# A change to a kernel

A Trainium2 kernel in Tile for eight cores. Each change is traced through the code before it is run; then its result is given, and at the end why.

## The reference

~~~python
import jax, jax.numpy as jnp
from jax import lax
import numpy as np
D_MODEL = 2048
BATCH = 1
SEQ = 256
DEPTH = 1
D_MIX = D_MODEL
D_CONF = D_MIX // 2
D_SC = D_MIX - D_CONF
CONF_KERNEL = 31
SC_KERNEL = 3
D_IN_PROJ = 2 * D_CONF + 3 * D_SC
PEER_HEADS = 8
N_KEYS = 128
N_EXPERTS = N_KEYS * N_KEYS
D_KEY = 256
D_HALF = D_KEY // 2
TOPK_HALF = 16
TOPK = 16
TOKEN_BLOCK = 128
LN_EPS = 1e-5
DEEPNORM_ALPHA = (2.0 * DEPTH) ** 0.25
DEEPNORM_BETA = (8.0 * DEPTH) ** -0.25
kernel_name = 'hybrid_conformer_shortconv_peer_layer'
def layer_norm(x, g, b):
    xf = x.astype(jnp.float32)
    mu = jnp.mean(xf, axis=-1, keepdims=True)
    var = jnp.mean(jnp.square(xf - mu), axis=-1, keepdims=True)
    y = (xf - mu) * lax.rsqrt(var + LN_EPS) * g.astype(jnp.float32) + b.astype(jnp.float32)
    return y.astype(x.dtype)
def causal_depthwise_conv(x, w, b):
    k, c = w.shape
    y = lax.conv_general_dilated(
        x, w[:, None, :].astype(x.dtype), window_strides=(1,), padding=[(k - 1, 0)],
        dimension_numbers=('NWC', 'WIO', 'NWC'), feature_group_count=c)
    return y + b
def peer_block(x_tok, w_q, sub_keys, peer_u, peer_v):
    t = x_tok.shape[0]
    q = (x_tok @ w_q).reshape(t, PEER_HEADS, 2, D_HALF)
    s = jnp.einsum('thpc,hpnc->thpn', q, sub_keys).astype(jnp.float32)
    s1, i1 = lax.top_k(s[:, :, 0], TOPK_HALF)
    s2, i2 = lax.top_k(s[:, :, 1], TOPK_HALF)
    cand = (s1[..., :, None] + s2[..., None, :]).reshape(t, PEER_HEADS, TOPK_HALF * TOPK_HALF)
    top_s, ci = lax.top_k(cand, TOPK)
    e1 = jnp.take_along_axis(i1, ci // TOPK_HALF, axis=-1)
    e2 = jnp.take_along_axis(i2, ci % TOPK_HALF, axis=-1)
    experts = e1 * N_KEYS + e2
    g = jax.nn.softmax(top_s, axis=-1)
    u_sel = peer_u[experts]
    act = jax.nn.gelu(jnp.einsum('td,thkd->thk', x_tok, u_sel), approximate=False)
    coef = act * g.astype(act.dtype)
    v_sel = peer_v[experts]
    return jnp.einsum('thk,thkd->td', coef, v_sel)
def setup_float32(seed: int = 0) -> dict:
    key = jax.random.key(0)
    ks = jax.random.split(key, 20)
    f32 = jnp.float32
    L = DEPTH
    def nrm(k, shape, scale):
        return jax.random.normal(k, shape, f32) * scale
    return {
        'x': jax.random.normal(ks[0], (BATCH, SEQ, D_MODEL), f32),
        'w_in': nrm(ks[1], (L, D_MODEL, D_IN_PROJ), D_MODEL ** -0.5),
        'b_in': nrm(ks[2], (L, D_IN_PROJ), 0.02),
        'conf_conv_w': nrm(ks[3], (L, CONF_KERNEL, D_CONF), CONF_KERNEL ** -0.5),
        'conf_conv_b': nrm(ks[4], (L, D_CONF), 0.02),
        'conf_ln_g': 1.0 + nrm(ks[5], (L, D_CONF), 0.02),
        'conf_ln_b': nrm(ks[6], (L, D_CONF), 0.02),
        'sc_conv_w': nrm(ks[7], (L, SC_KERNEL, D_SC), SC_KERNEL ** -0.5),
        'sc_conv_b': nrm(ks[8], (L, D_SC), 0.02),
        'w_out': nrm(ks[9], (L, D_MIX, D_MODEL), D_MIX ** -0.5 * DEEPNORM_BETA),
        'b_out': nrm(ks[10], (L, D_MODEL), 0.02),
        'ln1_g': 1.0 + nrm(ks[11], (L, D_MODEL), 0.02),
        'ln1_b': nrm(ks[12], (L, D_MODEL), 0.02),
        'w_q': nrm(ks[13], (L, D_MODEL, PEER_HEADS * D_KEY), D_MODEL ** -0.5),
        'sub_keys': nrm(ks[14], (L, PEER_HEADS, 2, N_KEYS, D_HALF), D_HALF ** -0.5),
        'peer_u': nrm(ks[15], (L, N_EXPERTS, D_MODEL), D_MODEL ** -0.5),
        'peer_v': nrm(ks[16], (L, N_EXPERTS, D_MODEL), DEEPNORM_BETA),
        'ln2_g': 1.0 + nrm(ks[17], (L, D_MODEL), 0.02),
        'ln2_b': nrm(ks[18], (L, D_MODEL), 0.02),
    }
def reference_float32(x, w_in, b_in, conf_conv_w, conf_conv_b, conf_ln_g, conf_ln_b,
              sc_conv_w, sc_conv_b, w_out, b_out, ln1_g, ln1_b,
              w_q, sub_keys, peer_u, peer_v, ln2_g, ln2_b):
    splits = [D_CONF, 2 * D_CONF, 2 * D_CONF + D_SC, 2 * D_CONF + 2 * D_SC]
    for l in range(DEPTH):
        h = x @ w_in[l] + b_in[l]
        a_val, a_gate, sc_b, sc_c, sc_h = jnp.split(h, splits, axis=-1)
        a = a_val * jax.nn.sigmoid(a_gate)
        a = causal_depthwise_conv(a, conf_conv_w[l], conf_conv_b[l])
        a = jax.nn.silu(layer_norm(a, conf_ln_g[l], conf_ln_b[l]))
        s = sc_b * causal_depthwise_conv(sc_c * sc_h, sc_conv_w[l], sc_conv_b[l])
        y = jnp.concatenate([a, s], axis=-1) @ w_out[l] + b_out[l]
        x = layer_norm(DEEPNORM_ALPHA * x + y, ln1_g[l], ln1_b[l])
        x_blocks = x.reshape(-1, TOKEN_BLOCK, D_MODEL)
        wq_l, sk_l, u_l, v_l = w_q[l], sub_keys[l], peer_u[l], peer_v[l]
        f = lax.map(lambda xb: peer_block(xb, wq_l, sk_l, u_l, v_l), x_blocks)
        f = f.reshape(x.shape)
        x = layer_norm(DEEPNORM_ALPHA * x + f, ln2_g[l], ln2_b[l])
    return x
_drawn_inputs = setup_float32
def setup_float32(seed=0):
    import zlib
    import numpy as np
    out = dict(_drawn_inputs(seed))
    spreads = {}
    factors = {'conf_ln_g': 2.901, 'conf_ln_b': 3.508, 'sc_conv_b': 2.734, 'ln2_g': 2.826, 'ln2_b': 2.842}
    for name, (base, spread) in spreads.items():
        noise = np.random.default_rng([zlib.crc32(name.encode()), seed]).standard_normal(out[name].shape)
        drawn = base * np.exp(spread * noise) if base else spread * noise
        out[name] = __import__('jax').numpy.asarray(drawn.astype(out[name].dtype))
    for name, factor in factors.items():
        out[name] = (out[name] * factor).astype(out[name].dtype)
    return out
def setup_inputs():
    return {k: jnp.asarray(v).astype(jnp.bfloat16) for k, v in setup_float32(0).items()}
def reference(**inputs):
    out = reference_float32(**{k: v.astype(jnp.float32) for k, v in inputs.items()})
    return jax.tree.map(lambda v: v.astype(jnp.bfloat16), out)
~~~

## The kernel

This version passes the check below. Lines that stand in the diff are not repeated here, as marked.

~~~python
import numpy as np
import ml_dtypes
import concourse.bass as bass
import concourse.tile as tile
from concourse import mybir
BF = mybir.dt.bfloat16
F16 = mybir.dt.float16
F32 = mybir.dt.float32
U32 = mybir.dt.uint32
AF = mybir.ActivationFunctionType
OP = mybir.AluOpType
AX = mybir.AxisListType
GROUPS = [list(range(8))]
ALL = ("core_a", "core_b", "hbm")
ALPHA = 2.0 ** 0.25
EPS = 1e-5
NEG = -3.0e38
def input_shard_spec():
    return {
        "conf_conv_w": (None, None, ALL),
        "conf_conv_b": (None, ALL),
        "sc_conv_w": (None, None, ALL),
        "sc_conv_b": (None, ALL),
        "w_out": (None, None, ALL),
        "b_out": (None, ALL),
        "w_q": (None, None, ALL),
        "sub_keys": (None, ALL, None, None, None),
        "peer_u": (None, ALL, None),
        "peer_v": (None, ALL, None),
    }
def _constants():
# ... lines 32 to 45 stand in the diff
    out = outs[0]
    pid = nc.partition_id()
    pidv = nc.vector.partition_id()
    const_d = nc.inline_tensor(_constants())
    E = mybir.EngineType
    from contextlib import ExitStack
# ... lines 52 to 57 stand in the diff
        st.enter_context(tc.manual_schedule(engines={E.PE, E.Activation, E.DVE, E.SP, E.Pool}))
        def gate(dma, trigger):
            tc.add_manual_dep(dma.ins, trigger.ins.name, mybir.DependencyInfo(mybir.DependencyClass.Sync, mybir.DependencyReason.DATA), reason="send first")
        cst = per.tile([128, 256], BF, name="cst")
        selm = per.tile([128, 1152], BF, name="selm")
        identb = cst[:, 0:128]
        iota = cst[:, 128:256]
# ... lines 65 to 71 stand in the diff
        vecbT = per.tile([128, 48], F32, name="vecbT")
        keysT = per.tile([128, 2, 128], BF, name="keysT")
        r_mine = per.tile([128, 520], F16, name="r_mine")
# ... lines 75 to 82 stand in the diff
        ph1 = p1.__enter__()
        x_sb = ph1.tile([128, 2, 2048], BF, name="x_sb")
        xT = ph1.tile([128, 16, 256], BF, name="xT")
        win = ph1.tile([128, 5, 16, 128], BF, name="win")
        wout = ph1.tile([128, 16, 256], BF, name="wout")
        wq = ph1.tile([128, 16, 256], BF, name="wq")
        diag = ph1.tile([128, 34, 128], BF, name="diag")
        glu = ph1.tile([128, 288], F16, name="glu")
        scp = ph1.tile([128, 258], F16, name="scp")
        sg = ph1.tile([128, 256], F32, name="sg")
        cc_sb = ph1.tile([128, 256], F32, name="cc_sb")
        cs_sb = ph1.tile([128, 256], F32, name="cs_sb")
        sq = ph1.tile([128, 2, 256], BF, name="sq")
        a_mine = ph1.tile([128, 264], F16, name="a_mine")
        s_mine = ph1.tile([128, 256], F16, name="s_mine")
        a_all = ph1.tile([128, 8, 264], F16, name="a_all")
        s_all = ph1.tile([128, 8, 256], F16, name="s_all")
        a_n = ph1.tile([128, 8, 256], F16, name="a_n")
        yT = ph1.tile([128, 8, 256], F16, name="yT")
        keys = ph1.tile([128, 2, 128], BF, name="keys")
        r_all = ph1.tile([128, 8, 520], F16, name="r_all")
        xres = ph1.tile([128, 2, 256], F32, name="xres")
        dum = per.tile([128, 8], F32, name="dum")
        x = ins["x"]
# ... lines 107 to 113 stand in the diff
        nc.vector.memset(vec[:], 0.0)
        nc.vector.memset(vecb[:], 0.0)
        nc.vector.memset(dum[:], 0.0)
        nc.scalar.dma_start(out=cst[:], in_=const_d[:, 0:256])
# ... lines 118 to 134 stand in the diff
        nc.gpsimd.dma_start(out=vecb[32:48, :], in_=ins["ln1_b"][0].rearrange("(a c) -> a c", c=128))
        nc.gpsimd.dma_start(out=keys[:], in_=ins["sub_keys"][0, 0].rearrange("h n c -> n h c"))
        nc.scalar.activation(dum[:, 0:1], dum[:, 1:2], AF.Sigmoid)
        nc.vector.tensor_copy(ident16[:], identb)
        nc.vector.memset(ones16[:], 1.0)
        mhalf = per.tile([128, 2], F32, name="mhalf")
        nc.vector.memset(mhalf[:], -0.5)
        nc.vector.memset(glu[:, 0:30], 0.0)
        nc.vector.memset(scp[:, 0:2], 0.0)
        def x_transpose(tt, h):
            pt = pst.tile([128, 8, 128], BF, name="pt")
            for k in range(8):
                nc.tensor.transpose(pt[:, k], x_sb[:, tt, (h * 8 + k) * 128:(h * 8 + k + 1) * 128], identb)
            dst = xT[:, h * 8:(h + 1) * 8, tt * 128:(tt + 1) * 128]
            if h == 0:
                nc.vector.tensor_copy(dst, pt[:])
            else:
                nc.scalar.copy(dst, pt[:])
        x_transpose(0, 0)
        x_transpose(0, 1)
        x_transpose(1, 0)
        x_transpose(1, 1)
        pv = pst.tile([128, 128], BF, name="pt")
        nc.tensor.transpose(pv[:], vec[:], identb)
        nc.vector.tensor_copy(vecT[:], pv[:, 0:48])
        def col(i):
            return vecT[:, i:i + 1]
# ... lines 162 to 168 stand in the diff
                hp[s] = psm.tile([128, 256], F32, name="mm")
            for k in range(lo, hi):
                nc.tensor.matmul(hp[s][:], lhsT=win[:, s, k, :], rhs=xT[:, k, :], start=(k == 0), stop=(k == 15))
        in_proj(1)
        nc.scalar.activation(sg[:], hp[1][:], AF.Sigmoid, bias=col(1))
        in_proj(0)
        nc.vector.scalar_tensor_tensor(glu[:, 30:286], hp[0][:], col(0), sg[:], OP.add, OP.mult)
        nc.scalar.activation(dum[:, 0:1], dum[:, 1:2], AF.Silu)
        pv2 = pst.tile([128, 128], BF, name="pt")
        nc.tensor.transpose(pv2[:], vecb[:], identb)
        nc.vector.tensor_copy(vecbT[:], pv2[:, 0:48])
        pk = pst.tile([128, 2, 128], BF, name="pt")
        for h in range(2):
            nc.tensor.transpose(pk[:, h], keys[:, h], identb)
        nc.vector.tensor_copy(keysT[:], pk[:])
        for k in range(3):
            nc.vector.tensor_scalar(diag[:, 31 + k], identb, col(37 + k), None, OP.mult)
        pc = psm.tile([128, 256], F32, name="mm")
        for k in range(31):
            nc.tensor.matmul(pc[:], lhsT=diag[:, k], rhs=glu[:, k:k + 256], start=(k == 0), stop=(k == 30))
        nc.scalar.activation(sq[:, 0], pc[:], AF.Square, bias=col(36))
        nc.vector.tensor_scalar(a_mine[:, 0:256], pc[:], col(36), None, OP.add)
        def send_stats(dst, v_list, q_list, n):
            ps = psm.tile([128, 4], F32, name="mm")
            m = len(v_list)
            for tt in range(2):
                for o, lst in ((0, v_list), (2, q_list)):
                    for j in range(m):
                        nc.tensor.matmul(ps[:, o + tt:o + tt + 1], lhsT=lst[j][:, tt * 128:(tt + 1) * 128], rhs=ones16[:, 0:1], start=(j == 0), stop=(j == m - 1))
            d32 = dst.bitcast(F32)
            nc.vector.tensor_scalar(d32[:, 0:2], ps[:, 0:2], 1.0 / n, None, OP.mult)
            nc.scalar.activation(d32[:, 2:4], ps[:, 2:4], AF.Copy, bias=EPS / 8, scale=1.0 / n)
        in_proj(3, 0, 4)
        send_stats(a_mine[:, 256:264], [a_mine[:, 0:256]], [sq[:, 0]], 1024)
        def bcast(cc, i, dst, src):
            return cc.remote_dma_broadcast_einops(dst[:].bitcast(U32), src[:].bitcast(U32), remote_sem=cc.sems[i], repeat="R p f -> S p R f")
# ... lines 205 to 211 stand in the diff
            nc.vector.scalar_tensor_tensor(scp[:, 2:258], hp[4][:], col(4), cc_sb[:], OP.add, OP.mult)
            for j in range(2):
                nc.vector.tensor_scalar(
                    xres[:, j], xT[:, bass.ds(pidv * 2 + j, 1), :].rearrange("p a t -> p (a t)"), ALPHA, col(41 + j), OP.mult, OP.add
                )
            in_proj(2)
            pc2 = psm.tile([128, 256], F32, name="mm")
            for k in range(3):
                nc.tensor.matmul(pc2[:], lhsT=diag[:, 31 + k], rhs=scp[:, k:k + 256], start=(k == 0), stop=(k == 2))
            nc.scalar.activation(cs_sb[:], pc2[:], AF.Identity, bias=col(40))
            nc.vector.scalar_tensor_tensor(s_mine[:], hp[2][:], col(2), cs_sb[:], OP.add, OP.mult)
            inc_s = bcast(cc, 1, s_all, s_mine)
# ... lines 224 to 244 stand in the diff
                    nc.scalar.copy(dst, pt[:])
        def ln_rows(every, off, slot, base):
            t = tiny[:, base:base + 16]
            nc.vector.tensor_reduce(t[:, 0:4], every[:, :, off:off + 8].bitcast(F32).rearrange("p r s -> p s r"), AX.X, OP.add)
            for tt in range(2):
                nc.vector.scalar_tensor_tensor(t[:, 4 + tt:5 + tt], t[:, tt:tt + 1], t[:, tt:tt + 1], t[:, 2 + tt:3 + tt], OP.mult, OP.subtract)
            nc.vector.tensor_scalar(t[:, 4:6], t[:, 4:6], -1.0, EPS, OP.mult, OP.max)
            nc.gpsimd.tensor_tensor(t[:, 8:10], t[:, 4:6], mhalf[:], OP.pow)
            dg = per.tile([128, 4, 128], F16, name="dg")
            nc.vector.tensor_tensor(t[:, 10:12], t[:, 0:2], t[:, 8:10], OP.mult)
            for j in range(2):
                nc.vector.tensor_scalar(dg[:, j], ident16[:], t[:, 8 + j:9 + j], None, OP.mult)
            psa = psm.tile([128, 256], F32, name="mm")
            nc.tensor.matmul(psa[:], lhsT=ones16[:], rhs=dg[:, 0:2].rearrange("p a b -> p (a b)"), start=True, stop=True)
            nc.scalar.copy(lnb[:, slot, :], psa[:])
            for j in range(2, 4):
                nc.vector.tensor_scalar(dg[:, j], ident16[:], t[:, 8 + j:9 + j], None, OP.mult)
            psb = psm.tile([128, 256], F32, name="mm")
            nc.tensor.matmul(psb[:], lhsT=ones16[:], rhs=dg[:, 2:4].rearrange("p a b -> p (a b)"), start=True, stop=True)
            nc.scalar.copy(lnb[:, slot + 1, :], psb[:])
        ln_rows(a_all, 256, 0, 0)
        po = [psm.tile([128, 256], F32, name="mm") for _ in range(2)]
# ... lines 267 to 273 stand in the diff
            nc.vector.tensor_tensor(a_n[:, s8], a_n[:, s8], lnb[:, 1:2, :].to_broadcast([128, 2, 256]), OP.subtract)
            if hh % 2 == 0:
                for j in range(hh * 2, hh * 2 + 2):
                    nc.scalar.activation(yT[:, j], a_n[:, j], AF.Silu, bias=colb(8 + j), scale=colb(j))
            else:
                for j in range(hh * 2, hh * 2 + 2):
                    nc.vector.tensor_scalar(a_n[:, j], a_n[:, j], colb(j), colb(8 + j), OP.mult, OP.add)
                nc.scalar.activation(yT[:, s8], a_n[:, s8], AF.Silu)
            for k in range(hh * 2, hh * 2 + 2):
                for j in range(2):
                    nc.tensor.matmul(po[j][:], lhsT=wout[:, k, j * 128:(j + 1) * 128], rhs=yT[:, k, :], start=False, stop=(k == 7))
# ... lines 285 to 292 stand in the diff
            cc.wait_inc(cc.sems[0], inc, acquire=[r_all[:]])
        gate(load_u(1), trig_r)
        for et in range(2, 5):
            load_u(et)
        ln_rows(r_all, 512, 2, 16)
        transpose_u(1, "aa")
        pq2 = [psm.tile([128, 256], F32, name="mm") for _ in range(2)]
        pA = [psm.tile([128, 256], F32, name="mm") for _ in range(2)]
        for R in range(8):
            v = x1T[:, 2 * R:2 * R + 2]
# ... lines 303 to 323 stand in the diff
            load_u(et)
        for j in range(2):
            nc.scalar.activation(gel[:, j], pA[j][:], AF.Gelu)
        pss = psm.tile([128, 4, 128], F32, name="mm")
# ... lines 328 to 334 stand in the diff
        cand = p2.tile([128, 2, 256], F32, name="cand")
# ... lines 336 to 365 stand in the diff
                top[:, 2 * tt + 1, :].unsqueeze(1).to_broadcast([128, 16, 16]),
# ... lines 367 to 525 stand in the diff
~~~

## The check

Each version is built for the chip and then run in the instruction-level simulator with its race detector on. The run must end, and the outputs must be finite and agree with the reference within bounds. A version can fail by a data race, a semaphore race, a deadlock, NaN or inf, wrong values, a read of memory that it has not written, or a refusal by the build. The simulator fills memory that was never written with NaN and refuses most reads of bytes that still belong to an earlier tile. Tile gives a tile its slot at its first write; tiles of one tag take their slots in the order in which the code first writes them, while other ready work may be reordered; a deadlock over slots is found when the kernel is built.

## Change 1, to the kernel above

~~~diff
--- before.py
+++ after.py
@@ -32,14 +32,10 @@
     c = np.zeros((128, 128 * 11), np.float32)
     c[:, 0:128] = np.eye(128)
     c[:, 128:256] = np.arange(128)[None, :]
-    for ch in range(4):
-        for tt in range(2):
-            base = 256 + (ch * 2 + tt) * 128
-            for r in range(8):
-                for a in range(16):
-                    c[r * 16 + a, base + ch * 32 + tt * 16 + a] = 1.0
     p = np.arange(128)
-    c[:, 1280:1408] = 0.25 * ((p[:, None] % 32) == (p[None, :] % 32))
+    for g in range(8):
+        c[p, 256 + g * 128 + g * 16 + p % 16] = 1.0
+    c[:, 1280:1408] = 0.125 * ((p[:, None] % 16) == (p[None, :] % 16))
     return c.astype(ml_dtypes.bfloat16)
 def kernel(tc, ins, outs):
     nc = tc.nc
@@ -52,6 +48,7 @@
     with ExitStack() as st:
         per = st.enter_context(tc.sbuf_pool(name="per", bufs=1))
         ust = st.enter_context(tc.sbuf_pool(name="ust", bufs=5))
+        utp = st.enter_context(tc.sbuf_pool(name="utp", bufs=16))
         pst = st.enter_context(tc.psum_pool(name="pst", bufs=2))
         psm = st.enter_context(tc.psum_pool(name="psm", bufs=5))
         psf = st.enter_context(tc.psum_pool(name="psf", bufs=1))
@@ -65,7 +62,6 @@
         ident16 = per.tile([128, 128], F16, name="ident16")
         ones16 = per.tile([128, 128], F16, name="ones16")
         comb = per.tile([128, 128], F32, name="comb")
-        UT = per.tile([128, 16, 2048], BF, name="UT")
         vec = per.tile([128, 128], BF, name="vec")
         vecb = per.tile([128, 128], BF, name="vecb")
         vecT = per.tile([128, 48], F32, name="vecT")
@@ -75,8 +71,8 @@
         x1T = per.tile([128, 16, 256], F16, name="x1T")
         lnb = per.tile([128, 4, 256], F16, name="lnb")
         tiny = per.tile([128, 96], F32, name="tiny")
-        g2 = per.tile([128, 512], BF, name="g2")
-        b2 = per.tile([128, 512], BF, name="b2")
+        g2 = per.tile([128, 256], BF, name="g2")
+        b2 = per.tile([128, 256], BF, name="b2")
         qT = per.tile([128, 2, 256], F16, name="qT")
         s_sb = per.tile([128, 4, 128], F32, name="s_sb")
         p1 = tc.sbuf_pool(name="p1", bufs=1)
@@ -107,7 +103,8 @@
         w_in = ins["w_in"]
         win_v = w_in[0].rearrange("(k p) (s c) -> p s k c", p=128, s=5)
         peer_u = ins["peer_u"][0].rearrange("(e p) d -> e p d", p=128)
-        peer_v = ins["peer_v"][0].rearrange("(e p) d -> p e d", p=128)
+        peer_v = ins["peer_v"][0].rearrange("(e p) d -> e p d", p=128)
+        w_out_v = ins["w_out"][0].rearrange("(k p) c -> p k c", p=128)
         b_in = ins["b_in"][0].rearrange("(s c) -> s c", s=5)
         def load_win(s, lo, hi):
             return nc.sync.dma_start(out=win[:, s, lo:hi], in_=win_v[:, s, lo:hi, bass.ds(pid * 128, 128)])
@@ -118,17 +115,18 @@
         for tt in range(2):
             nc.sync.dma_start(out=x_sb[:, tt, :], in_=x[0, tt * 128:(tt + 1) * 128, :])
         nc.scalar.dma_start(out=vec[5:36, :], in_=ins["conf_conv_w"][0])
-        nc.gpsimd.dma_start(out=vec[36:37, :], in_=ins["conf_conv_b"][:, :])
-        nc.gpsimd.dma_start(out=vec[0:5, :], in_=b_in[:, bass.ds(pid * 128, 128)])
+        nc.scalar.dma_start(out=vec[36:37, :], in_=ins["conf_conv_b"][:, :])
         nc.gpsimd.dma_start(out=vec[37:40, :], in_=ins["sc_conv_w"][0])
         nc.gpsimd.dma_start(out=vec[40:41, :], in_=ins["sc_conv_b"][:, :])
         nc.gpsimd.dma_start(out=vec[41:43, :], in_=ins["b_out"][0].rearrange("(a c) -> a c", c=128))
+        nc.gpsimd.dma_start(out=vec[0:5, :], in_=b_in[:, bass.ds(pid * 128, 128)])
         load_win(1, 0, 8)
         load_win(1, 8, 16)
         load_win(0, 0, 8)
         load_win(0, 8, 16)
         load_win(3, 0, 16)
         load_win(4, 0, 16)
+        load_win(2, 0, 16)
         nc.gpsimd.dma_start(out=vecb[0:8, :], in_=ins["conf_ln_g"][0].rearrange("(a c) -> a c", c=128))
         nc.gpsimd.dma_start(out=vecb[8:16, :], in_=ins["conf_ln_b"][0].rearrange("(a c) -> a c", c=128))
         nc.gpsimd.dma_start(out=vecb[16:32, :], in_=ins["ln1_g"][0].rearrange("(a c) -> a c", c=128))
@@ -162,7 +160,10 @@
         def colb(i):
             return vecbT[:, i:i + 1]
         for k in range(31):
-            nc.vector.tensor_scalar(diag[:, k], identb, col(5 + k), None, OP.mult)
+            if k < 26:
+                nc.vector.tensor_scalar(diag[:, k], identb, col(5 + k), None, OP.mult)
+            else:
+                nc.scalar.activation(diag[:, k], identb, AF.Copy, scale=col(5 + k))
         hp = {}
         def in_proj(s, lo=0, hi=16):
             if lo == 0:
@@ -205,7 +206,8 @@
         with tc.collective(replica_groups=GROUPS, shared_outs=[a_all[:], s_all[:]], sems=2) as cc:
             inc_a = bcast(cc, 0, a_all, a_mine)
             trig_a = cc.last_trigger
-            gate(load_win(2, 0, 16), trig_a)
+            gate(nc.sync.dma_start(out=wout[:, 8:16], in_=w_out_v[:, 8:16]), trig_a)
+            nc.sync.dma_start(out=wout[:, 0:8], in_=w_out_v[:, 0:8])
             in_proj(3, 4, 16)
             nc.scalar.activation(cc_sb[:], hp[3][:], AF.Identity, bias=col(3))
             in_proj(4)
@@ -224,21 +226,20 @@
             trig_s = cc.last_trigger
             cc.wait_inc(cc.sems[0], inc_a, acquire=[a_all[:]])
             cc.wait_inc(cc.sems[1], inc_s, acquire=[s_all[:]])
-        d = nc.sync.dma_start(out=wout[:, 8:16], in_=ins["w_out"][0].rearrange("(k p) c -> p k c", p=128)[:, 8:16])
-        gate(d, trig_s)
-        nc.sync.dma_start(out=wout[:, 0:8], in_=ins["w_out"][0].rearrange("(k p) c -> p k c", p=128)[:, 0:8])
         un = {}
         def load_u(et):
             un[et] = ust.tile([128, 2048], BF, name="un")
             return nc.sync.dma_start(out=un[et][:], in_=peer_u[et])
-        load_u(0)
+        gate(load_u(0), trig_s)
         nc.sync.dma_start(out=wq[:], in_=ins["w_q"][0].rearrange("(k p) c -> p k c", p=128))
+        UT = {}
         def transpose_u(et, engines):
+            UT[et] = utp.tile([128, 16, 128], BF, name="ut")
             for h in range(2):
                 pt = pst.tile([128, 8, 128], BF, name="pt")
                 for k in range(8):
                     nc.tensor.transpose(pt[:, k], un[et][:, (h * 8 + k) * 128:(h * 8 + k + 1) * 128], identb)
-                dst = UT[:, h * 8:(h + 1) * 8, et * 128:(et + 1) * 128]
+                dst = UT[et][:, h * 8:(h + 1) * 8, :]
                 if engines[h] == "v":
                     nc.vector.tensor_copy(dst, pt[:])
                 else:
@@ -267,7 +268,7 @@
         for j in range(2):
             for k in range(8):
                 nc.tensor.matmul(po[j][:], lhsT=wout[:, 8 + k, j * 128:(j + 1) * 128], rhs=s_all[:, k, :], start=(k == 0), stop=False)
-        transpose_u(0, "vv")
+        transpose_u(0, "aa")
         for hh in range(4):
             s8 = slice(hh * 2, hh * 2 + 2)
             nc.vector.tensor_tensor(a_n[:, s8], a_all[:, s8, 0:256], lnb[:, 0:1, :].to_broadcast([128, 2, 256]), OP.mult)
@@ -285,8 +286,8 @@
         for j in range(2):
             nc.vector.tensor_tensor(r_mine[:, j * 256:(j + 1) * 256], po[j][:], xres[:, j], OP.add)
             nc.scalar.activation(sq[:, j], r_mine[:, j * 256:(j + 1) * 256], AF.Square)
+        send_stats(r_mine[:, 512:520], [r_mine[:, 0:256], r_mine[:, 256:512]], [sq[:, 0], sq[:, 1]], 2048)
         nc.scalar.activation(dum[:, 0:1], dum[:, 1:2], AF.Gelu)
-        send_stats(r_mine[:, 512:520], [r_mine[:, 0:256], r_mine[:, 256:512]], [sq[:, 0], sq[:, 1]], 2048)
         with tc.collective(replica_groups=GROUPS, shared_outs=[r_all[:]], sems=1) as cc:
             inc = bcast(cc, 0, r_all, r_mine)
             trig_r = cc.last_trigger
@@ -303,21 +304,23 @@
             rv = r_all[:, R, 0:512].rearrange("p (j t) -> p j t", j=2)
             nc.vector.tensor_tensor(v, rv, lnb[:, 2:3, :].to_broadcast([128, 2, 256]), OP.mult)
             nc.vector.tensor_tensor(v, v, lnb[:, 3:4, :].to_broadcast([128, 2, 256]), OP.subtract)
-            k = 2 * R
-            nc.vector.tensor_scalar(x1T[:, k], x1T[:, k], colb(16 + k), colb(32 + k), OP.mult, OP.add)
-            k = 2 * R + 1
-            nc.scalar.activation(x1T[:, k], x1T[:, k], AF.Identity, bias=colb(32 + k), scale=colb(16 + k))
+            for k in (2 * R, 2 * R + 1):
+                if k % 4 == 0:
+                    nc.vector.tensor_scalar(x1T[:, k], x1T[:, k], colb(16 + k), colb(32 + k), OP.mult, OP.add)
+                else:
+                    nc.scalar.activation(x1T[:, k], x1T[:, k], AF.Identity, bias=colb(32 + k), scale=colb(16 + k))
             for k in (2 * R, 2 * R + 1):
                 for j in range(2):
                     nc.tensor.matmul(pq2[j][:], lhsT=wq[:, k, j * 128:(j + 1) * 128], rhs=x1T[:, k, :], start=(k == 0), stop=(k == 15))
                 for j in range(2):
-                    nc.tensor.matmul(pA[j][:], lhsT=UT[:, k, j * 128:(j + 1) * 128], rhs=x1T[:, k, :], start=(k == 0), stop=(k == 15))
+                    nc.tensor.matmul(pA[j][:], lhsT=UT[j][:, k], rhs=x1T[:, k, :], start=(k == 0), stop=(k == 15))
         nc.vector.tensor_copy(qT[:, 0], pq2[0][:])
         nc.scalar.copy(qT[:, 1], pq2[1][:])
         p1.__exit__(None, None, None)
         p2 = st.enter_context(tc.sbuf_pool(name="p2", bufs=1, reuse_waits="tile"))
         p2r = st.enter_context(tc.sbuf_pool(name="p2r", bufs=3, reuse_waits="tile"))
-        vst = st.enter_context(tc.sbuf_pool(name="vst", bufs=5, reuse_waits="tile"))
+        ohp = st.enter_context(tc.sbuf_pool(name="ohp", bufs=9, reuse_waits="tile"))
+        vst = st.enter_context(tc.sbuf_pool(name="vst", bufs=9, reuse_waits="tile"))
         gel = p2.tile([128, 16, 256], F16, name="gel")
         transpose_u(2, "aa")
         for et in range(5, 8):
@@ -328,7 +331,8 @@
         for tt in range(2):
             for j in range(2):
                 nc.tensor.matmul(pss[:, tt * 2 + j], lhsT=qT[:, j, tt * 128:(tt + 1) * 128], rhs=keysT[:, j], start=True, stop=True)
-        nc.vector.tensor_copy(s_sb[:], pss[:])
+        nc.vector.tensor_copy(s_sb[:, 0:2], pss[:, 0:2])
+        nc.scalar.copy(s_sb[:, 2:4], pss[:, 2:4])
         top = p2.tile([128, 4, 16], F32, name="top")
         idx = p2.tile([128, 4, 16], U32, name="idx")
         rep = p2.tile([128, 4, 128], F32, name="rep")
@@ -336,30 +340,26 @@
         crep = p2.tile([128, 2, 256], F32, name="crep")
         ctop = p2.tile([128, 2, 16], F32, name="ctop")
         cidx = p2.tile([128, 2, 16], U32, name="cidx")
+        ge = p2.tile([128, 2, 16], F32, name="ge")
+        sel = [p2.tile([128, 48], F16, name=f"sel{t}") for t in range(2)]
+        selr = [p2.tile([16, 8, 48], F16, name=f"selr{t}") for t in range(2)]
+        selc = p2.tile([16, 2, 3, 128], F16, name="selc")
+        selT = [p2.tile([128, 3, 16], F32, name=f"selT{t}") for t in range(2)]
+        ab = p2.tile([128, 2, 2, 16], U32, name="ab")
+        abf = p2.tile([128, 2, 2, 16], F16, name="abf")
+        idf = p2.tile([128, 4, 16], F16, name="idf")
+        oh = p2.tile([128, 2, 16, 16], F16, name="oh")
+        gsend = [p2.tile([128, 8, 16, 16], F16, name=f"gsend{t}") for t in range(2)]
+        grecv = [p2.tile([128, 8, 16, 16], F16, name=f"grecv{t}") for t in range(2)]
         def top16(vals, tv, ti, scratch):
             nc.vector.max(tv[:, 0:8], vals)
             nc.vector.max_index(ti[:, 0:8], tv[:, 0:8], vals)
             nc.vector.match_replace(scratch, tv[:, 0:8], vals, NEG)
             nc.vector.max(tv[:, 8:16], scratch)
             nc.vector.max_index(ti[:, 8:16], tv[:, 8:16], scratch)
-        def experts(et):
-            ps = psm.tile([128, 256], F32, name="mm")
-            for k in range(16):
-                nc.tensor.matmul(ps[:], lhsT=UT[:, k, et * 128:(et + 1) * 128], rhs=x1T[:, k, :], start=(k == 0), stop=(k == 15))
-            nc.scalar.activation(gel[:, et], ps[:], AF.Gelu)
-        vts = {}
-        def load_v(c, h):
-            vts[c, h] = vst.tile([128, 8, 512], BF, name="vt")
-            return nc.sync.dma_start(out=vts[c, h][:], in_=peer_v[:, h * 8:(h + 1) * 8, c * 512:(c + 1) * 512])
-        def step(et):
-            if et + 1 < 16:
-                transpose_u(et + 1, "aa")
-                if et + 6 < 16:
-                    load_u(et + 6)
-            experts(et)
-        for n in range(4):
-            top16(s_sb[:, n], top[:, n], idx[:, n], rep[:, n])
-        for tt in range(2):
+        def topk(tt):
+            for n in (2 * tt, 2 * tt + 1):
+                top16(s_sb[:, n], top[:, n], idx[:, n], rep[:, n])
             nc.vector.tensor_tensor(
                 cand[:, tt].rearrange("p (a b) -> p a b", a=16),
                 top[:, 2 * tt, :].unsqueeze(2).to_broadcast([128, 16, 16]),
@@ -367,159 +367,192 @@
                 OP.add,
             )
             top16(cand[:, tt], ctop[:, tt], cidx[:, tt], crep[:, tt])
-        nm = tiny[:, 32:34]
-        se = tiny[:, 34:36]
-        ge = p2.tile([128, 2, 16], F32, name="ge")
-        nc.vector.tensor_scalar(nm, ctop[:, :, 0], -1.0, None, OP.mult)
-        sel = p2.tile([128, 2, 48], F16, name="sel")
-        ab = p2.tile([128, 2, 2, 16], U32, name="ab")
-        nc.vector.tensor_scalar(ab[:, :, 0], cidx[:], 4, None, OP.logical_shift_right)
-        nc.vector.tensor_scalar(ab[:, :, 1], cidx[:], 15, None, OP.bitwise_and)
-        abf = p2.tile([128, 4, 16], F16, name="abf")
-        nc.vector.tensor_copy(abf[:], ab[:].rearrange("p t h k -> p (t h) k"))
-        idf = p2.tile([128, 4, 16], F16, name="idf")
-        nc.vector.tensor_copy(idf[:], idx[:])
-        oh = p2.tile([128, 4, 16, 16], F16, name="oh")
-        nc.vector.tensor_tensor(
-            oh[:].rearrange("p n k s -> p (n k) s"), abf[:].rearrange("p n k -> p (n k)").unsqueeze(2).to_broadcast([128, 64, 16]),
-            iota[:, 0:16].unsqueeze(1).to_broadcast([128, 64, 16]), OP.is_equal)
-        nc.vector.tensor_tensor(oh[:], oh[:], idf[:].unsqueeze(2).to_broadcast([128, 4, 16, 16]), OP.mult)
-        with nc.allow_low_precision(reason="exact small integers"):
-            nc.vector.tensor_reduce(sel[:, :, 0:32], oh[:].rearrange("p (t h) k s -> p t (h k) s", t=2), AX.X, OP.add)
-        for et in range(2, 6):
-            step(et)
-        for tt in range(2):
-            nc.scalar.activation(ge[:, tt], ctop[:, tt], AF.Exp, bias=nm[:, tt:tt + 1], accum_out=se[:, tt:tt + 1])
-        nc.vector.reciprocal(se, se)
-        for tt in range(2):
-            nc.vector.tensor_scalar(sel[:, tt, 32:48], ge[:, tt], se[:, tt:tt + 1], None, OP.mult)
-        selr = p2.tile([16, 8, 2, 48], F16, name="selr")
-        with tc.collective(replica_groups=GROUPS, shared_outs=[selr[:]], sems=1) as cc:
-            inc = cc.remote_dma_broadcast_einops(selr[:], sel[:], remote_sem=cc.sems[0], rearrange="R (S a) t c -> S a R t c")
-            cc.wait_inc(cc.sems[0], inc, acquire=[selr[:]])
-        step(6)
-        step(7)
-        xo = p2.tile([128, 16, 32], F16, name="xo")
-        for tt in range(2):
-            nc.vector.tensor_copy(xo[:, :, tt * 16:(tt + 1) * 16], x1T[:, :, bass.ds(pidv * 16 + tt * 128, 16)])
-        pr = psf.tile([128, 512], F32, name="pr")
-        for k in range(16):
-            c, b = k // 4, k % 4
-            nc.tensor.matmul(pr[c * 32:(c + 1) * 32, b * 128:(b + 1) * 128], lhsT=xo[:, k], rhs=ident16[:], start=True, stop=True,
-                             skip_group_check=True)
-        zres = p2.tile([128, 512], F32, name="zres")
-        nc.vector.tensor_scalar(zres[:], pr[:], ALPHA, None, OP.mult)
-        step(8)
-        selc = p2.tile([16, 2, 3, 128], F16, name="selc")
-        for tt in range(2):
-            nc.vector.tensor_copy(selc[:, tt].rearrange("p c (r k) -> p c r k", r=8), selr[:, :, tt, :].rearrange("p r (c k) -> p c r k", c=3))
-        pq = pst.tile([128, 3, 2, 16], F16, name="pt")
-        for tt in range(2):
+            nm = tiny[:, 32 + tt:33 + tt]
+            se = tiny[:, 34 + tt:35 + tt]
+            nc.vector.tensor_scalar(nm, ctop[:, tt, 0:1], -1.0, None, OP.mult)
+            nc.scalar.activation(ge[:, tt], ctop[:, tt], AF.Exp, bias=nm, accum_out=se)
+            nc.vector.tensor_scalar(ab[:, tt, 0], cidx[:, tt], 4, None, OP.logical_shift_right)
+            nc.vector.tensor_scalar(ab[:, tt, 1], cidx[:, tt], 15, None, OP.bitwise_and)
+            nc.vector.tensor_copy(abf[:, tt], ab[:, tt])
+            nc.vector.tensor_copy(idf[:, 2 * tt:2 * tt + 2], idx[:, 2 * tt:2 * tt + 2])
+            nc.vector.tensor_tensor(
+                oh[:].rearrange("p n k s -> p (n k) s"), abf[:, tt].rearrange("p n k -> p (n k)").unsqueeze(2).to_broadcast([128, 32, 16]),
+                iota[:, 0:16].unsqueeze(1).to_broadcast([128, 32, 16]), OP.is_equal)
+            nc.vector.tensor_tensor(oh[:], oh[:], idf[:, 2 * tt:2 * tt + 2].unsqueeze(2).to_broadcast([128, 2, 16, 16]), OP.mult)
+            with nc.allow_low_precision(reason="exact small integers"):
+                nc.vector.tensor_reduce(sel[tt][:, 0:32], oh[:].rearrange("p n k s -> p (n k) s"), AX.X, OP.add)
+            nc.vector.reciprocal(se, se)
+            nc.vector.tensor_scalar(sel[tt][:, 32:48], ge[:, tt], se, None, OP.mult)
+            with tc.collective(replica_groups=GROUPS, shared_outs=[selr[tt][:]], sems=1) as cc:
+                inc = cc.remote_dma_broadcast_einops(selr[tt][:], sel[tt][:], remote_sem=cc.sems[0], rearrange="R (S a) c -> S a R c")
+                cc.wait_inc(cc.sems[0], inc, acquire=[selr[tt][:]])
+        last = {}
+        def experts(et):
+            ps = psm.tile([128, 256], F32, name="mm")
+            for k in range(16):
+                nc.tensor.matmul(ps[:], lhsT=UT[et][:, k], rhs=x1T[:, k, :], start=(k == 0), stop=(k == 15))
+            last[et] = nc.scalar.activation(gel[:, et], ps[:], AF.Gelu)
+        vts = {}
+        def load_v(et, after):
+            if et < 9:
+                vts[et] = vst.tile([128, 2048], BF, name="vt")
+            else:
+                vts[et] = utp.tile([128, 2048], BF, name="vt2", tag="ut")
+            gate(nc.sync.dma_start(out=vts[et][:], in_=peer_v[et]), last[after])
+        def step(et):
+            if et + 1 < 16:
+                transpose_u(et + 1, "aa")
+                if et + 6 < 16:
+                    load_u(et + 6)
+            experts(et)
+            if 3 <= et < 15:
+                load_v(et - 3, et - 1)
+        def selections(tt):
+            nc.vector.tensor_copy(selc[:, tt].rearrange("p c (r k) -> p c r k", r=8), selr[tt][:].rearrange("p r (c k) -> p c r k", c=3))
+            pq = pst.tile([128, 3, 16], F16, name="pt")
             for c in range(3):
-                nc.tensor.transpose(pq[:, c, tt], selc[:, tt, c], ident16[0:16, 0:16])
-        selT = p2.tile([128, 3, 32], F32, name="selT")
-        nc.vector.tensor_copy(selT[:], pq[:].rearrange("p c t a -> p c (t a)"))
-        gsend = p2.tile([128, 8, 16, 32], F16, name="gsend", tag="gx")
-        grecv = p2.tile([128, 8, 16, 32], F16, name="grecv")
-        ohp = st.enter_context(tc.sbuf_pool(name="ohp", bufs=9, reuse_waits="tile"))
-        def group(q4):
+                nc.tensor.transpose(pq[:, c], selc[:, tt, c], ident16[0:16, 0:16])
+            nc.vector.tensor_copy(selT[tt][:], pq[:])
+        def onehots(tt, q4):
             ps = psm.tile([128, 4, 128], F32, name="mm")
             for u in range(4):
                 t = q4 * 4 + u
                 e1 = ohp.tile([128, 128], F16, name="e1")
                 e2 = ohp.tile([128, 128], F16, name="e2")
-                nc.vector.tensor_scalar(e1[:], iota, selT[:, 0, t:t + 1], None, OP.is_equal)
-                nc.vector.tensor_scalar(e2[:], iota, selT[:, 1, t:t + 1], selT[:, 2, t:t + 1], OP.is_equal, OP.mult)
+                nc.vector.tensor_scalar(e1[:], iota, selT[tt][:, 0, t:t + 1], None, OP.is_equal)
+                nc.vector.tensor_scalar(e2[:], iota, selT[tt][:, 1, t:t + 1], selT[tt][:, 2, t:t + 1], OP.is_equal, OP.mult)
                 nc.tensor.matmul(ps[:, u], lhsT=e2[:], rhs=e1[:], start=True, stop=True)
             nc.scalar.copy(
-                gsend[:, :, :, q4 * 4:(q4 + 1) * 4].rearrange("p s i t -> p (s i) t"),
+                gsend[tt][:, :, :, q4 * 4:(q4 + 1) * 4].rearrange("p s i t -> p (s i) t"),
                 ps[:].rearrange("p t i -> p i t"))
+        def g_exchange(tt):
+            with tc.collective(replica_groups=GROUPS, shared_outs=[grecv[tt][:]], sems=1) as cc:
+                inc = cc.remote_dma_broadcast_einops(
+                    grecv[tt][:].rearrange("p r i t -> p r (i t)"), gsend[tt][:].rearrange("p r i t -> p r (i t)"),
+                    remote_sem=cc.sems[0], rearrange="R p S f -> S p R f")
+                cc.wait_inc(cc.sems[0], inc, acquire=[grecv[tt][:]])
+        coef = gel
+        def coefs(tt, lo, hi):
+            for et in range(lo, hi):
+                v = coef[:, et, tt * 128:(tt + 1) * 128].rearrange("p (r a) -> p r a", r=8)
+                nc.vector.tensor_tensor(v, v, grecv[tt][:, :, et, :], OP.mult)
+        topk(0)
+        step(2)
+        step(3)
+        step(4)
+        topk(1)
+        step(5)
+        selections(0)
+        step(6)
+        onehots(0, 0)
+        step(7)
+        selections(1)
+        onehots(0, 1)
+        onehots(0, 2)
+        step(8)
+        onehots(0, 3)
+        g_exchange(0)
+        onehots(1, 0)
         step(9)
-        for q4 in range(4):
-            group(q4)
-            if q4 % 2 == 1:
-                step(10 + q4 // 2)
-        for q4 in range(4, 8):
-            group(q4)
-            if q4 % 2 == 1:
-                step(10 + q4 // 2)
-        for c in range(4):
-            for h in range(2):
-                load_v(c, h) if c * 2 + h < 5 else None
-        with tc.collective(replica_groups=GROUPS, shared_outs=[grecv[:]], sems=1) as cc:
-            inc = cc.remote_dma_broadcast_einops(
-                grecv[:].rearrange("p r i t -> p r (i t)"), gsend[:].rearrange("p r i t -> p r (i t)"),
-                remote_sem=cc.sems[0], rearrange="R p S f -> S p R f")
-            cc.wait_inc(cc.sems[0], inc, acquire=[grecv[:]])
+        onehots(1, 1)
+        onehots(1, 2)
+        step(10)
+        onehots(1, 3)
+        g_exchange(1)
+        xz = []
+        for tt in range(2):
+            z0 = p2.tile([128, 2176], F16, name=f"xz{tt}")
+            nc.gpsimd.memset(z0[:], 0.0)
+            nc.vector.tensor_scalar(
+                z0[:].rearrange("p (c x) -> p c x", x=272)[:, :, 0:256].rearrange("p c (b y) -> p c b y", y=128)[:, :, :, 0:16],
+                x1T[:, :, bass.ds(pidv * 16 + tt * 128, 16)].rearrange("p (c b) a -> p c b a", b=2), ALPHA, None, OP.mult)
+            xz.append(z0)
+        nc.gpsimd.dma_start(out=selm[:], in_=const_d[:, 256:1408])
+        for c in range(8):
+            sl = slice(c * 16, (c + 1) * 16)
+            nc.gpsimd.dma_start(out=g2[sl, :], in_=ins["ln2_g"][0:1, c * 256:(c + 1) * 256].to_broadcast([16, 256]))
+            nc.gpsimd.dma_start(out=b2[sl, :], in_=ins["ln2_b"][0:1, c * 256:(c + 1) * 256].to_broadcast([16, 256]))
+        step(11)
+        step(12)
+        step(13)
+        coefs(0, 0, 13)
         step(14)
         step(15)
-        coef = gel
-        for et in range(16):
-            nc.vector.tensor_tensor(
-                coef[:, et].rearrange("p (t r a) -> p t r a", t=2, r=8),
-                gel[:, et].rearrange("p (t r a) -> p t r a", t=2, r=8),
-                grecv[:, :, et, :].rearrange("p r (t a) -> p t r a", t=2), OP.mult)
-        nc.gpsimd.dma_start(out=selm[:], in_=const_d[:, 256:1408])
-        for c in range(4):
-            sl = slice(c * 32, (c + 1) * 32)
-            nc.gpsimd.dma_start(out=g2[sl, :], in_=ins["ln2_g"][0:1, c * 512:(c + 1) * 512].to_broadcast([32, 512]))
-            nc.gpsimd.dma_start(out=b2[sl, :], in_=ins["ln2_b"][0:1, c * 512:(c + 1) * 512].to_broadcast([32, 512]))
-        pf = psf.tile([128, 512], F32, name="pr")
-        n = 0
-        pend = []
-        def collect():
-            m, fr = pend.pop(0)
-            nc.tensor.matmul(pf[:], lhsT=selm[:, m * 128:(m + 1) * 128], rhs=fr[:], start=(m == 0), stop=(m == 7))
-        for c in range(4):
-            for tt in range(2):
-                ps = psm.tile([128, 512], F32, name="mm")
-                for et in range(16):
-                    nc.tensor.matmul(ps[:], lhsT=coef[:, et, tt * 128:(tt + 1) * 128], rhs=vts[c, et // 8][:, et % 8], start=(et == 0), stop=(et == 15))
-                if tt == 1:
-                    for h in range(2):
-                        i = c * 2 + 5 + h
-                        if i < 8:
-                            load_v(i // 2, i % 2)
-                if pend:
-                    collect()
-                fs = p2r.tile([128, 512], F16, name="fs")
-                fr = p2r.tile([128, 512], F16, name="fr")
-                nc.scalar.copy(fs[:], ps[:])
-                with tc.collective(replica_groups=GROUPS, shared_outs=[fr[:]], sems=1) as cc:
-                    inc = cc.remote_dma_broadcast_einops(fr[:], fs[:], remote_sem=cc.sems[0], rearrange="R (S a) f -> S (R a) f")
-                    cc.wait_inc(cc.sems[0], inc, acquire=[fr[:]])
-                pend.append((n, fr))
-                n += 1
+        for et in range(12, 16):
+            load_v(et, et - 1)
+        coefs(0, 13, 16)
+        coefs(1, 0, 16)
+        pfs = {}
+        def residual(tt):
+            for b in range(2):
+                for c2 in range(8):
+                    nc.tensor.matmul(pfs[tt][:, b * 128:(b + 1) * 128], lhsT=xz[tt][:, (2 * c2 + b) * 128:(2 * c2 + b + 1) * 128], rhs=ident16[:],
+                                     start=False, stop=False, skip_group_check=True)
+        frs = {}
+        def second(tt, c):
+            ps = psm.tile([128, 512], F32, name="mm")
+            for et in range(16):
+                nc.tensor.matmul(ps[:], lhsT=coef[:, et, tt * 128:(tt + 1) * 128], rhs=vts[et][:, c * 512:(c + 1) * 512], start=(et == 0), stop=(et == 15))
+            fs = p2r.tile([128, 512], F16, name="fs")
+            fr = p2r.tile([128, 512], F16, name="fr")
+            nc.scalar.copy(fs[:], ps[:])
+            with tc.collective(replica_groups=GROUPS, shared_outs=[fr[:]], sems=1) as cc:
+                inc = cc.remote_dma_broadcast_einops(fr[:], fs[:], remote_sem=cc.sems[0], rearrange="R (S a) f -> S (R a) f")
+                cc.wait_inc(cc.sems[0], inc, acquire=[fr[:]])
+            frs[tt, c] = fr
+        def collect(tt, c):
+            if c == 0:
+                pfs[tt] = psf.tile([128, 256], F32, name="pr")
+            for h in range(2):
+                g = 2 * c + h
+                nc.tensor.matmul(pfs[tt][:], lhsT=selm[:, g * 128:(g + 1) * 128], rhs=frs[tt, c][:, h * 256:(h + 1) * 256], start=(g == 0), stop=(g == 7),
+                                 skip_group_check=True)
+        def final_norm(tt):
+            pf = pfs[tt]
+            t = tiny[:, 40 + tt * 16:56 + tt * 16]
+            bs, mv, rs = t[:, 0:6], t[:, 6:8], t[:, 8:9]
+            nc.vector.bn_stats(bs, pf[:])
+            nc.vector.bn_aggr(mv, bs)
+            nc.vector.scalar_tensor_tensor(mv[:, 1:2], mv[:, 0:1], mv[:, 0:1], mv[:, 1:2], OP.mult, OP.add)
+            pcmb = psm.tile([128, 2], F32, name="mm")
+            nc.tensor.matmul(pcmb[:], lhsT=comb[:], rhs=mv, start=True, stop=True)
+            cm = t[:, 10:12]
+            nc.vector.tensor_copy(cm, pcmb[:])
+            nc.vector.scalar_tensor_tensor(rs, cm[:, 0:1], cm[:, 0:1], cm[:, 1:2], OP.mult, OP.subtract)
+            nc.vector.tensor_scalar(rs, rs, -1.0, 0.0, OP.mult, OP.max)
+            nc.vector.tensor_scalar(rs, rs, EPS, None, OP.add)
+            nc.gpsimd.tensor_tensor(rs, rs, mhalf[:, 0:1], OP.pow)
+            z = p2.tile([128, 256], F32, name=f"z{tt}")
+            nc.vector.scalar_tensor_tensor(z[:], pf[:], cm[:, 0:1], g2[:], OP.subtract, OP.mult)
+            zo = p2.tile([128, 256], BF, name=f"zo{tt}")
+            nc.vector.scalar_tensor_tensor(zo[:], z[:], rs, b2[:], OP.mult, OP.add)
+            zall = p2.tile([128, 8, 256], BF, name=f"zall{tt}")
+            with tc.collective(replica_groups=GROUPS, shared_outs=[zall[:]], sems=1) as cc:
+                inc = bcast(cc, 0, zall, zo)
+                cc.wait_inc(cc.sems[0], inc, acquire=[zall[:]])
+            for c2 in range(8):
+                eng = nc.sync if c2 % 2 == 0 else nc.gpsimd
+                eng.dma_start(
+                    out=out[0, tt * 128:(tt + 1) * 128, c2 * 256:(c2 + 1) * 256].rearrange("(r a) f -> a r f", a=16),
+                    in_=zall[c2 * 16:(c2 + 1) * 16])
         nc.vector.tensor_copy(comb[:], selm[:, 1024:1152])
-        collect()
-        z = p2.tile([128, 512], F32, name="z")
-        nc.vector.tensor_tensor(z[:], pf[:], zres[:], OP.add)
-        bs = tiny[:, 40:46]
-        mv = tiny[:, 46:48]
-        nc.vector.bn_stats(bs, z[:])
-        nc.vector.bn_aggr(mv, bs)
-        nc.vector.scalar_tensor_tensor(mv[:, 1:2], mv[:, 0:1], mv[:, 0:1], mv[:, 1:2], OP.mult, OP.add)
-        pcmb = psm.tile([128, 2], F32, name="mm")
-        nc.tensor.matmul(pcmb[:], lhsT=comb[:], rhs=mv, start=True, stop=True)
-        cm = tiny[:, 50:52]
-        nc.vector.tensor_copy(cm, pcmb[:])
-        rs = tiny[:, 52:53]
-        nc.vector.scalar_tensor_tensor(rs, cm[:, 0:1], cm[:, 0:1], cm[:, 1:2], OP.mult, OP.subtract)
-        nc.vector.tensor_scalar(rs, rs, -1.0, 0.0, OP.mult, OP.max)
-        nc.vector.tensor_scalar(rs, rs, EPS, None, OP.add)
-        nc.gpsimd.tensor_tensor(rs, rs, mhalf[:, 0:1], OP.pow)
-        nc.vector.tensor_scalar(z[:], z[:], cm[:, 0:1], rs, OP.subtract, OP.mult)
-        nc.vector.tensor_tensor(z[:], z[:], g2[:], OP.mult)
-        zo = p2.tile([128, 512], BF, name="zo")
-        nc.vector.tensor_tensor(zo[:], z[:], b2[:], OP.add)
-        zall = p2.tile([128, 8, 512], BF, name="zall", tag="gx")
-        with tc.collective(replica_groups=GROUPS, shared_outs=[zall[:]], sems=1) as cc:
-            inc = bcast(cc, 0, zall, zo)
-            cc.wait_inc(cc.sems[0], inc, acquire=[zall[:]])
-        for c in range(4):
-            for tt in range(2):
-                p0 = c * 32 + tt * 16
-                eng = nc.sync if tt == 0 else nc.scalar
-                eng.dma_start(
-                    out=out[0, tt * 128:(tt + 1) * 128, c * 512:(c + 1) * 512].rearrange("(r a) f -> a r f", a=16),
-                    in_=zall[p0:p0 + 16])
+        second(0, 0)
+        second(0, 1)
+        collect(0, 0)
+        residual(0)
+        second(0, 2)
+        collect(0, 1)
+        second(0, 3)
+        collect(0, 2)
+        second(1, 0)
+        collect(0, 3)
+        final_norm(0)
+        second(1, 1)
+        collect(1, 0)
+        residual(1)
+        second(1, 2)
+        collect(1, 1)
+        second(1, 3)
+        collect(1, 2)
+        collect(1, 3)
+        final_norm(1)
~~~

### Trace

1. Hunks in order.
- Constants: eight selectors of 16 columns, and comb 0.125 over p%16.
- New pool utp, 16 slots, replaces UT. g2 and b2 become [128,256].
- peer_v is viewed "e p d". w_out_v is new.
- vec DMAs are reordered and load_win(2) moves early. diag 26..30 go to ScalarE.
- wout loads are gated on trig_a, load_u(0) on trig_s. transpose_u writes UT[et].
- The Gelu warm-up moves after send_stats. x1T affines are split by k%4. s_sb is copied by two engines.
- Selection, G exchange and the second product are split by tt: sel, selr, selT, gsend, grecv, xz, pfs, z, zo, zall. load_v takes slots from vst or tag "ut".

2. Constants. `c[p, 256 + g * 128 + g * 16 + p % 16] = 1.0` puts row r*16+a into column g*16+a of block g. `collect` uses g = 2c+h with columns h*256.., so partition g*16+a sums fr[r*16+a] over eight r. For c=0 g is 0,1; for c=3 it is 6,7. comb averages eight feature blocks per token: 8 × 0.125 = 1. comb lies at 1280-256 = 1024, as `selm[:, 1024:1152]` reads. The layouts agree.

3. SBUF bytes per partition.
- per: cst 512, selm 2304, ident16 256, ones16 256, comb 512, vec and vecb 512, vecT and vecbT 384, keysT 512, r_mine 1040 (1056 padded), x1T 8192, lnb 2048, tiny 384, g2 and b2 1024, qT 1024, s_sb 2048, dum 32, mhalf 32, dg 1024. Sum 22112.
- utp 16*4096 = 65536; ust 20480.
- p2: gel 8192, top and idx 512, rep, cand and crep 6144, ctop, cidx and ge 384, sel 192, selr 1536, selc 1536, selT 384, ab, abf and idf 512, oh 1024, gsend 8192, grecv 8192, xz 8704, z 2048, zo 1024, zall 8192. Sum 56768.
- p2r 6144, ohp 18*256 = 4608, vst 36864.
- Total 212512. The Trainium skill's SBUF page gives 224 less 16 KiB, 212992. It fits with a few hundred bytes left. The phase with p1 (95616) is smaller. Small reservations of the builder are not printed, so the margin stays a residual risk.

4. Do vt2 and "ut" block each other? The order of first writes is UT0..13, vt2(9) in step(12), UT14, vt2(10), UT15, vt2(11), vt2(12..15). With 16 slots, vt2(9) takes the fifteenth and UT14 the sixteenth. vt2(10) then needs UT0, whose readers are the pA matmuls, long issued. UT15 needs UT1, likewise. vt2(11) needs UT2 (experts(2)), and vt2(15) needs UT6 (experts(6)). Every reader comes earlier in the code. Slot size is 16*128*2 = 2048*2 bytes. That `name` serves as the tag follows from pt, pv and pk living in two banks.

5. Gates on SP. step(3) issues load_u(9), then `load_v(0, 2)` waiting on last[2]. load_u(9) needs slot un4, read by transpose_u(4) in the same step before it. In step(14), load_v(11) waits on last[13]. load_v(12..15) wait on last[11..14], all set. No ScalarE instruction before such a trigger needs a DMA queued after the gate. For wout and load_u(0) the triggers are trig_a and trig_s, both assigned before use. No cycle arises.

6. Early part. load_win(2) is issued long before in_proj(2). All vec rows 0..42 are still loaded before the transpose. `nc.scalar.activation(diag[:, k], identb, AF.Copy, scale=col(5 + k))` takes a [128,1] pointer scale in SBUF, which the ScalarE page allows. k=26..30 are written before the convolution reads them. UT[0] and UT[1] are both transposed before `lhsT=UT[j][:, k]`.

7. Bank collision on pss? `nc.vector.tensor_copy(s_sb[:, 0:2], pss[:, 0:2])` and `nc.scalar.copy(s_sb[:, 2:4], pss[:, 2:4])` read one bank from two engines, and the PSUM page says even two reads collide. Both go through the one tile pss, and Tile serializes same-bank pairs of two engines within a tensor. Ordered.

8. topk(tt). cidx[:, tt] gives ab [128,2,16]; abf[:, tt] flattens to 32. oh is [128,2,16,16], multiplied by idf[:, 2tt:2tt+2] over s, and the reduction gives 32 values into sel[tt][:, 0:32]. The weights fill 32:48. nm and se are tiny 32..35, clear of ln_rows (0..31) and final_norm (40..71). oh is reused by tt=1 on VectorE with tracked dependencies. The reduction sits inside allow_low_precision.

9. Exchange of selections. sel[tt] [128,48], "R (S a) c -> S a R c", fills selr [16,8,48]. selc holds c, r, k; three transposes give [128,16] each, of even length. In onehots, q4=0..3 writes t 0..15 of gsend, and `(s i)` merges since 256 = 16*16. All four q4 of tt=0 precede g_exchange(0), and onehots(1,3) precedes g_exchange(1). ohp has nine slots per name, with matmul readers issued directly.

10. coefs. coefs(0,0,13) follows step(13), so gel 0..12 exist. 13..15 and all of tt=1 follow step(15). grecv[tt][:, :, et, :] is [128,8,16], matching v. Everything is covered once before `second`.

11. The residual. x sits at c*272+b*128+a and block (2c+b)*128 begins at c*256+b*128, so its column is c*16+a. For c=7, b=1: 1904+128+15 = 2047, inside block 1920..2047. A stray from c-1, b=1 lies at 16c-144+15, for c=7 -17, outside. The memset fills the zeros first. The matmul against ident16 yields xz[n,m], feature n at b*128+n. `residual` runs after collect(tt,0), where g=0 with start covered all 256 columns and set the bits, so it adds. For tt=1 it follows collect(1,0). ALPHA is in xz.

12. fr and pfs slots. fr has three: second(0,3) reuses the slot read by collect(0,0); second(1,0) that of collect(0,1); second(1,1) that of collect(0,2); second(1,3) that of collect(1,0). Each reader is issued earlier. psf has one slot: pfs[1] is first written in collect(1,0), after final_norm(0)'s readers. second(1,0) lies between, but touches psm.

13. final_norm. bn_stats reads [128,256] in PSUM. mv[1] becomes E[x²]; comb combines; rs = (var+EPS)^-0.5. z takes one PSUM input and g2 from SBUF. g2 row c*16.. holds columns c*256... zall[p, R, f] with p = c2*16+a goes to token R*16+a, columns c2*256. The eight DMAs per tt cover all of `out`. Pool out-DMAs wait on zall, which each core sends before them in the same order, so no cross-core cycle follows.

14. Weighing. No certain fault was found. Riskiest new access: vt2 over the UT slots, closed by the order of readers in step 4 and by `last[after]`. The remaining doubts are the margin of a few hundred bytes and the additional collectives, whose internals are not printed. The forecast is a pass.

Verdict before the run: it passes the check (chance of passing: 77 in 100).

### Result

The version passed the check.

## Why change 1 passed

A near version gave wrong values:

~~~text
AssertionError: relative error 7.390655e-01 > 2e-2
assert 0.739065466848058 < 0.02
~~~

From that version to this one:

~~~diff
--- before.py
+++ after.py
@@ -485,9 +485,8 @@
         pfs = {}
         def residual(tt):
-            pfs[tt] = psf.tile([128, 256], F32, name="pr")
             for b in range(2):
                 for c2 in range(8):
                     nc.tensor.matmul(pfs[tt][:, b * 128:(b + 1) * 128], lhsT=xz[tt][:, (2 * c2 + b) * 128:(2 * c2 + b + 1) * 128], rhs=ident16[:],
-                                     start=(c2 == 0), stop=False, skip_group_check=True)
+                                     start=False, stop=False, skip_group_check=True)
         frs = {}
         def second(tt, c):
@@ -503,7 +502,9 @@
             frs[tt, c] = fr
         def collect(tt, c):
+            if c == 0:
+                pfs[tt] = psf.tile([128, 256], F32, name="pr")
             for h in range(2):
                 g = 2 * c + h
-                nc.tensor.matmul(pfs[tt][:], lhsT=selm[:, g * 128:(g + 1) * 128], rhs=frs[tt, c][:, h * 256:(h + 1) * 256], start=False, stop=(g == 7),
+                nc.tensor.matmul(pfs[tt][:], lhsT=selm[:, g * 128:(g + 1) * 128], rhs=frs[tt, c][:, h * 256:(h + 1) * 256], start=(g == 0), stop=(g == 7),
                                  skip_group_check=True)
         def final_norm(tt):
@@ -536,15 +537,18 @@
                     in_=zall[c2 * 16:(c2 + 1) * 16])
         nc.vector.tensor_copy(comb[:], selm[:, 1024:1152])
+        second(0, 0)
+        second(0, 1)
+        collect(0, 0)
         residual(0)
-        second(0, 0)
-        for c in range(1, 4):
-            second(0, c)
-            collect(0, c - 1)
+        second(0, 2)
+        collect(0, 1)
+        second(0, 3)
+        collect(0, 2)
         second(1, 0)
         collect(0, 3)
         final_norm(0)
-        residual(1)
         second(1, 1)
         collect(1, 0)
+        residual(1)
         second(1, 2)
         collect(1, 1)
~~~

The near version broke in the `pfs[tt]` bank, which takes two families of matmuls.

The PSUM skill page gives the rule: a `start` matmul clears the written-bits of the whole 2 KiB bank in its quadrants, and a matmul without it overwrites wherever the bit is clear.

The near version's `residual` used `start=(c2 == 0)` once for each `b`. All eight `b=0` matmuls finish first. Then the start for `b=1` clears the bits of columns 0:128 too. The data stay, but the first `collect` matmul, with `start=False`, overwrites those columns. ALPHA times x1 is therefore lost for 128 of every 256 features, in both halves. Columns 128:256 keep their bits and add. That fits finite values with "relative error 7.390655e-01"; the share of the error was not recomputed.

This version has a single start per `pfs[tt]`, `start=(g == 0)`, covering all 256 columns. `residual` uses `start=False` and is called after `collect(tt, 0)`, so it adds. TensorE completes matmuls in program order, which keeps that start first.

On a chip. No chip run of this version is shown, and a pass in the simulator leaves that open.

The trace in hindsight. Step 11 decided it: "g=0 with start covered all 256 columns and set the bits, so it adds". That is the property whose loss broke the near version, though step 14 ranked the vt2 slots as riskier.

Step 12 is false in "second(1,0) lies between": `second(1, 0)` precedes `collect(0, 3)`. `second(1, 1)` is what lies between `final_norm(0)` and `collect(1, 0)`, and it also uses psm.

Recounted, step 3's sum of 212512 bytes and step 4's slot order hold.

Step 4's reading of `name` as tag is an inference. Step 12 orders only local readers of fr; peers' pushes into a reused slot were not examined. The pass closes the reading of `name` as tag and the margin of a few hundred bytes, both settled when the kernel is built; the peers' pushes and the collectives it closes for the checker only.

To carry over. When several matmul groups add into one PSUM bank, count the `start` matmuls in that bank and its quadrants. A second start on other columns makes the first group's next non-start matmul overwrite its sum.
